# A change to a kernel

A Trainium2 kernel in raw Bass. Each change is traced through the code before it is run; then its result is given, and at the end why.

## The inputs

From the reference program:

~~~python
D_MODEL = 1024
BATCH = 1
SEQ = 256
DEPTH = 2
GRID_W = 64
N_MIXERS = 2
NORM_EPS = 1e-6
ROPE_THETA = 10000.0
RET_HEADS = 4
RET_DK = 256
RET_DV = 512
RET_QK = RET_HEADS * RET_DK
RET_V = RET_HEADS * RET_DV
RET_CHUNK = 128
ATT_HEADS = 8
ATT_KV_HEADS = 2
ATT_HD = 128
ATT_GROUP = ATT_HEADS // ATT_KV_HEADS
ATT_Q = ATT_HEADS * ATT_HD
ATT_KV = ATT_KV_HEADS * ATT_HD
Q_BLOCK = 128
D_FF = 2816
N_EXPERTS = 8
TOP_K = 2
D_FF_EXPERT = 3584
kernel_name = 'hybrid_retention_gqa_moe_adaln_encoder'
_drawn_inputs = setup_inputs
def setup_inputs(seed: int = 0) -> dict:
    key = jax.random.key(seed)
    ks = iter(jax.random.split(key, 40))
    D = D_MODEL
    def nrm(shape, scale):
        return jax.random.normal(next(ks), shape, jnp.float32) * scale
    def gain(n):
        return 1.0 + nrm((n,), 0.02)
    a = 5.0 + jnp.arange(RET_HEADS, dtype=jnp.float32)
    base_logit = jnp.log(2.0 ** a - 1.0)
    inp = {}
    inp['x'] = nrm((BATCH, SEQ, D), 1.0)
    inp['c'] = nrm((BATCH, D), 1.0)
    inp['l0_ada_w'] = nrm((D, 6 * D), 0.5 * D ** -0.5)
    inp['l0_ada_b'] = nrm((6 * D,), 0.01)
    inp['l0_norm1_g'] = gain(D)
    inp['l0_norm2_g'] = gain(D)
    inp['l0_ret_w_in'] = nrm((D, 2 * RET_QK + 2 * RET_V), D ** -0.5)
    inp['l0_ret_decay_logit'] = base_logit[None, :] + nrm((2, RET_HEADS), 0.01)
    inp['l0_ret_gn_g'] = gain(RET_V)
    inp['l0_ret_w_out'] = nrm((RET_V, D), RET_V ** -0.5)
    inp['l0_ffn_w_gate'] = nrm((D, D_FF), D ** -0.5)
    inp['l0_ffn_w_up'] = nrm((D, D_FF), D ** -0.5)
    inp['l0_ffn_w_down'] = nrm((D_FF, D), D_FF ** -0.5)
    inp['l1_ada_w'] = nrm((D, 6 * D), 0.5 * D ** -0.5)
    inp['l1_ada_b'] = nrm((6 * D,), 0.01)
    inp['l1_norm1_g'] = gain(D)
    inp['l1_norm2_g'] = gain(D)
    inp['l1_attn_w_qkv'] = nrm((D, ATT_Q + 2 * ATT_KV), D ** -0.5)
    inp['l1_attn_q_norm_g'] = gain(ATT_HD)
    inp['l1_attn_k_norm_g'] = gain(ATT_HD)
    inp['l1_attn_w_out'] = nrm((ATT_Q, D), ATT_Q ** -0.5)
    inp['l1_moe_w_router'] = nrm((D, N_EXPERTS), D ** -0.5)
    inp['l1_moe_b_router'] = nrm((N_EXPERTS,), 0.01)
    inp['l1_moe_w_gate'] = nrm((N_EXPERTS, D, D_FF_EXPERT), D ** -0.5)
    inp['l1_moe_w_up'] = nrm((N_EXPERTS, D, D_FF_EXPERT), D ** -0.5)
    inp['l1_moe_w_down'] = nrm((N_EXPERTS, D_FF_EXPERT, D), D_FF_EXPERT ** -0.5)
    inp['final_ada_w'] = nrm((D, 2 * D), 0.5 * D ** -0.5)
    inp['final_ada_b'] = nrm((2 * D,), 0.01)
    inp['final_norm_g'] = gain(D)
    return inp
def setup_inputs(seed=0):
    import zlib
    import numpy as np
    out = dict(_drawn_inputs(seed))
    spreads = {}
    factors = {'l0_ada_b': 3.97,
     'l0_norm1_g': 5.802,
     'l0_norm2_g': 5.995,
     'l0_ret_gn_g': 6.686,
     'l1_ada_b': 4.733,
     'l1_norm1_g': 8.0,
     'l1_norm2_g': 18.632,
     'l1_attn_q_norm_g': 8.0,
     'l1_attn_k_norm_g': 8.0,
     'l1_moe_b_router': 29.209,
     'final_ada_b': 4.39,
     'final_norm_g': 7.756}
    for name, (base, spread) in spreads.items():
        noise = np.random.default_rng([zlib.crc32(name.encode()), seed]).standard_normal(out[name].shape)
        drawn = base * np.exp(spread * noise) if base else spread * noise
        out[name] = jnp.asarray(drawn.astype(out[name].dtype))
    for name, factor in factors.items():
        out[name] = (out[name] * factor).astype(out[name].dtype)
    return out
~~~

## The kernel

This version passes the check below. Parts that the changes do not touch are left out, as marked.

~~~python
from contextlib import ExitStack
import numpy as np
import concourse.bass as bass
from concourse import mybir
P = 128
D = 1024
SEQ = 256
TT = SEQ // P
KT = D // P
GRID_W = 64
RH, RDK, RDV = 4, 256, 512
RQK, RV = RH * RDK, RH * RDV
W_IN = 2 * RQK + 2 * RV
AH, AKV, AHD = 8, 2, 128
QKV = (AH + 2 * AKV) * AHD
FF = 2816
E = 8
# ... lines 18 to 28 left out
RING = 6
HRING = 3
CB = 512
U_RET = 0
N_IN = W_IN // CB
U_ROUT = U_RET + 2 * N_IN
FCH = 256
N_FF = FF // FCH
U_FF = U_ROUT + 2 * (RV // CB)
U_QKV = U_FF + 3 * N_FF
U_AOUT = U_QKV + 2 * (QKV // CB)
U_MOE = U_AOUT + 2 * (D // CB)
# ... lines 41 to 43 left out
SLOTS = 128
N_TAB = 16
AC = 256
ARING = 2
V_PRE = 8
V_IN = 16
V_FIN = 8
V_FF = 20
V_AT = 4
# ... lines 53 to 55 left out
C_IOTA = C_TRI + P
# ... lines 57 to 60 left out
C_EPS = C_AS + TT * 2 * 32
C_N = C_EPS + 8
def shape_constants():
# ... lines 64 to 68 left out
    tok = np.arange(SEQ)
    pos = [(tok // GRID_W).astype(np.float32), (tok % GRID_W).astype(np.float32)]
    for n, cc, cs in ((64, C_RC, C_RS), (32, C_AC, C_AS)):
        fr = (np.float32(ROPE_THETA) ** (-np.arange(n, dtype=np.float32) * np.float32(2.0) / np.float32(2 * n))).astype(np.float32)
        for half in range(2):
# ... lines 74 to 87 left out
def encoder(nc, x, c, l0_ada_w, l0_ada_b, l0_norm1_g, l0_norm2_g, l0_ret_w_in, l0_ret_decay_logit,
# ... lines 89 to 93 left out
    with ctx:
        base = (nc.sbuf_base + 31) // 32 * 32
        top = [0]
        def at(name, shape, offset, dt=F32):
            return nc.alloc_sbuf_tensor_at(name, [P] + shape, dt, offset=base + 4 * offset)
        def sb(name, shape, dt=F32):
            o = top[0]
            n = int(np.prod(shape))
            top[0] = o + (n + 7) // 8 * 8
            return at(name, shape, o, dt)
        def sem(name):
            return ctx.enter_context(nc.semaphore(name))
# ... lines 106 to 111 left out
        mods = sb("mods", [2, 3, D])
        xs = sb("xs", [TT, D])
        h_at = top[0]
        hs = sb("hs", [TT, D])
# ... lines 116 to 121 left out
        cst = sb("cst", [C_N])
        ccol = sb("ccol", [KT])
        cact = sb("cact", [KT])
# ... lines 125 to 130 stand in the diff
        gstat = sb("gstat", [8, 6])
        gmv = sb("gmv", [8, 2])
        groot = sb("groot", [8])
        grstd = sb("grstd", [8])
        pos = sb("pos", [TT, 2 * E])
        comb = sb("comb", [TT, E])
        meta = sb("meta", [2 * N_TAB + 8], I32)
        R = top[0]
        KW = 256
        hT_hi = at("hT_hi", [KT, SEQ], R, F32R)
        hT_lo = at("hT_lo", [KT, SEQ], R + 8 * KW, F32R)
        proj = at("proj", [N_IN, TT, CB], R + 16 * KW)
        dec = at("dec", [2, TT * SEQ], R + 4 * KW)
        rqT = at("rqT", [2, 2, SEQ], R + 8 * KW)
        rkT = at("rkT", [2, 2, SEQ], R + 12 * KW)
# ... lines 146 to 152 stand in the diff
        faT_lo = at("faT_lo", [2, SEQ], R + 22 * KW, F32R)
        oT_hi = at("oT_hi", [AH, SEQ], R, F32R)
# ... lines 155 to 167 left out
        moe = at("moe", [TT, D], R + 8 * KW)
        hh = at("hh", [TT, D], R + 16 * KW, F32R)
        hl = at("hl", [TT, D], R + 24 * KW, F32R)
        pick = at("pick", [TT, SLOTS], R + 32 * KW, F32R)
# ... lines 172 to 174 left out
        eaT_hi = at("eaT_hi", [4, SLOTS], R + 38 * KW, F32R)
        eaT_lo = at("eaT_lo", [4, SLOTS], R + 40 * KW, F32R)
# ... lines 177 to 184 stand in the diff
        rflag = at("rflag", [4, 8], R + 56 * KW)
        brt = at("brt", [E], R + 57 * KW)
        assert base + 4 * (R + 64 * KW) <= nc.sbuf_usable_end, (base + 4 * (R + 64 * KW), nc.sbuf_usable_end)
        bank = ctx.enter_context(nc.psum_tensor("bank", [P, 8, 512], F32))
# ... lines 189 to 192 left out
        iota = cst[:, C_IOTA:C_IOTA + P]
        eps = cst[:, C_EPS:C_EPS + 1]
# ... lines 195 to 197 left out
        w_used = sem("w_used")
# ... lines 199 to 220 left out
        hT_done = sem("hT_done")
# ... lines 222 to 224 left out
        gate_done = sem("gate_done")
# ... lines 226 to 233 left out
        y_done = sem("y_done")
        st_done = sem("st_done")
        yraw_done = sem("yraw_done")
        mv_done = sem("mv_done")
        groot_done = sem("groot_done")
        gated = sem("gated")
# ... lines 240 to 245 stand in the diff
        f_silu = sem("f_silu")
        f_act = sem("f_act")
# ... lines 248 to 267 left out
        r_w = sem("r_w")
        r_mm = sem("r_mm")
        r_d = sem("r_d")
        r_e = sem("r_e")
        r_sel = sem("r_sel")
        r_rank = sem("r_rank")
# ... lines 274 to 276 left out
        m_zero = sem("m_zero")
        pick_done = sem("pick_done")
# ... lines 279 to 290 left out
        scat = sem("scat")
        moe_add = sem("moe_add")
# ... lines 293 to 305 left out
        def _(sp):
            sp.sem_inc(w_used, RING)
            sp.sem_inc(a_free[0], 1)
            sp.sem_inc(a_free[1], 1)
# ... lines 310 to 315 stand in the diff
                dst_ap = stage[:, b % RING, :].rearrange("p (k n) -> p k n", k=nk)
                for ks in (slice(0, nk // 2), slice(nk // 2, nk)):
                    sp.dma_start(dst_ap[:, ks, :], src[:, ks, :]).then_inc(w_load[b % RING], 16)
            def load_pair(b, k0, cols, more=0):
                sp.wait_ge(w_used, b + more + 1)
# ... lines 321 to 343 left out
            for k in range(8):
                n, kg = k // 4, k % 4
# ... lines 346 to 361 left out
            for k in range(6):
                n, kg = k // 2, k % 2
# ... lines 364 to 366 left out
            for k in range(4):
                n, kg = k // 2, k % 2
# ... lines 369 to 390 left out
            passes = sp.value_load(meta[0:1, 2 * N_TAB:2 * N_TAB + 1], min_val=E, max_val=E + 3)
# ... lines 392 to 399 left out
            def link(ins):
                n_link[0] += 1
                ins.then_inc(p_link, 1)
                pool.wait_ge(p_link, n_link[0])
# ... lines 404 to 470 left out
        def _(act):
            n_link = [0]
            def link(ins):
                n_link[0] += 1
                ins.then_inc(s_link, 1)
                act.wait_ge(s_link, n_link[0])
            def high(b, more=0, occ=0):
                act.wait_ge(w_load[b % RING], 32 * (b // RING + 1) + occ * 32)
                act.wait_ge(w_used, RING + b - HRING + 1 + more)
                nc.scalar.copy(hi[:, b % HRING, :], stage[:, b % RING, :]).then_inc(hi_done, 1)
            def ada_take(b, dst_ap, more=0):
                act.wait_ge(a_sum, ARING + b + 1 + more)
                nc.scalar.copy(dst_ap, bank[:, 3, (b % ARING) * AC:(b % ARING + 1) * AC]).then_inc(a_out, 1)
# ... lines 484 to 489 stand in the diff
                    nc.scalar.activation(hs[:, t, :], xs[:, t, :], ACT.Square, accum_out=ssq[:, t:t + 1]).then_inc(s_link, 1)
                n_link[0] += TT
                for t in range(TT):
                    act.wait_ge(s_link, n_link[0] - TT + 1 + t)
                    nc.scalar.activation(root[:, t:t + 1], ssq[:, t:t + 1], ACT.Sqrt, scale=1.0 / D, bias=eps).then_inc(root_done, 1)
# ... lines 495 to 522 left out
            def in_after(it, k, first):
                if k == 0 and not first:
                    ada_take(V_PRE + 2, mod_at(it * (4 * AC) - 4 * AC + (V_PRE + 2) * AC), it * 4 - 4)
                    take_chunk(1, it * 3 - 2)
                if k == 1 and not first:
                    ada_take(V_PRE + 3, mod_at(it * (4 * AC) - 4 * AC + (V_PRE + 3) * AC), it * 4 - 4)
                if k == 2 and not first:
                    take_chunk(2, it * 3 - 1)
                if k == 3:
                    ada_take(V_PRE, mod_at(it * (4 * AC) + V_PRE * AC), it * 4)
                if k == 4:
                    ada_take(V_PRE + 1, mod_at(it * (4 * AC) + (V_PRE + 1) * AC), it * 4)
                    take_chunk(0, it * 3)
            act.wait_ge(aux_in, 32)
            link(nc.scalar.activation(decexp[:, :], declog[:, :], ACT.Exp, scale=-1.0))
            nc.scalar.activation(decln[:, :], decexp[:, :], ACT.Ln, bias=1.0).then_inc(ln_done, 1)
            in_body(0, True, 3)
            with act.Fori(1, N_IN // 3) as it:
# ... lines 541 to 548 stand in the diff
                    act.wait_ge(sc_done, h - 1)
                nc.scalar.copy(rqT[:, h % 2], bank[:, 4, :].rearrange("p (k n) -> p k n", k=2)).then_inc(qT_done, 1)
# ... lines 551 to 565 stand in the diff
                for t in range(TT):
                    nc.scalar.copy(proj[:, 4 + h, t, :], bank[:, (7, 2)[t], :]).then_inc(yraw_done, 1)
            for h in range(RH):
# ... lines 569 to 577 stand in the diff
                nc.scalar.copy(yT_hi[:, 4 * h:4 * h + 4, t * P:(t + 1) * P],
                               bank[:, 4 + i % 4, :].rearrange("p (k n) -> p k n", k=4)).then_inc(yT_hi_done, 1)
            def fin_take(a):
                v = V_PRE + V_IN + a
                if a >= ARING:
                    act.wait_ge(row_out[a % ARING], 16 * (a // ARING))
                ada_take(v, finrow[:, v % ARING, :])
                act.wait_ge(a_out, ARING + v + 1)
                act.dma_start(fin_dram[0:1, a * AC:(a + 1) * AC], finrow[0:1, v % ARING, :]).then_inc(row_out[a % ARING], 16)
# ... lines 587 to 599 stand in the diff
                act.wait_ge(w_used, RING + U_FF + 2 if isinstance(cc, int) and cc == 0 else cc * 3 + (RING + U_FF + 1))
                act.wait_ge(f_act, cc)
                nc.scalar.activation(fsil[:, :, :], bank[:, 0:2, 0:FCH], ACT.Silu).then_inc(f_silu, 1)
            def f_high_act(cc):
                act.wait_ge(f_tr, cc + 1)
                nc.scalar.copy(faT_hi[:, :, :], bank[:, 2, :].rearrange("p (k n) -> p k n", k=2)).then_inc(f_hi, 1)
# ... lines 606 to 609 left out
            def f_chunk(it, q, pair):
                b = U_FF + 2 + 3 * q
                cc = it * 2 + 1 + q
# ... lines 613 to 624 left out
            f_silu_step(N_FF - 1)
# ... lines 626 to 634 stand in the diff
            def qkv_take(n):
                act.wait_ge(w_used, RING + U_QKV + 2 * n + 2)
# ... lines 637 to 657 left out
            def soft(h):
# ... lines 659 to 661 left out
                for t in range(TT):
                    ins = nc.scalar.activation(prob[:, h % 2, t, :], bank[:, 4 + h % 2, t * SEQ:(t + 1) * SEQ], ACT.Exp,
                                               bias=asm[:, h, 1, t:t + 1], scale=float(AHD) ** -0.5,
# ... lines 665 to 671 left out
            def o_take(h):
                act.wait_ge(at_o, h + 1)
                nc.scalar.copy(oT_hi[:, h, :], bank[:, h % 2, 0:SEQ]).then_inc(o_hi, 1)
            for h in range(AH + 2):
# ... lines 676 to 678 left out
                    pT_take(h - 1)
# ... lines 680 to 691 stand in the diff
            nc.scalar.activation(rsm[:, :, 5, 0:1], rsm[:, :, 4, 0:1], ACT.Exp).then_inc(r_e, 1)
            def take_gathered(w):
                act.wait_ge(gath, w * 2 + 1)
                nc.scalar.copy(hg_hi[:, :, :], bank[:, 6:8, :].rearrange("p b (k n) -> p (b k) n", k=4)).then_inc(hg_hi_done, 1)
# ... lines 696 to 737 left out
            passes = act.value_load(meta[0:1, 2 * N_TAB:2 * N_TAB + 1], min_val=E, max_val=E + 3)
# ... lines 739 to 748 left out
        def _(dve):
            n_link = [0]
            def link(ins):
                n_link[0] += 1
                ins.then_inc(v_link, 1)
                dve.wait_ge(v_link, n_link[0])
            def low(b, more=0):
                dve.wait_ge(hi_done, b + 1 + more)
                nc.vector.tensor_tensor(lo[:, b % RING, :], stage[:, b % RING, :],
                                        hi[:, b % HRING, :].bitcast(F32), ALU.subtract).then_inc(lo_done, 1)
            def ada(b, n, half=0):
# ... lines 760 to 763 left out
                for k in range(KT):
# ... lines 765 to 768 left out
                    if k < KT - 1:
                        ins.then_inc(a_step, 1)
                        dve.wait_ge(a_step, (KT - 1) * n + k + 1 + more * (KT - 1))
                    else:
# ... lines 773 to 785 stand in the diff
                    link(nc.vector.reciprocal(rstd[:, t:t + 1], root[:, t:t + 1]))
                    link(nc.vector.scalar_tensor_tensor(out=hs[:, t, :], in0=xs[:, t, :], scalar=rstd[:, t:t + 1],
                                                        in1=m[:, 1, :], op0=ALU.mult, op1=ALU.mult))
                    nc.vector.tensor_tensor(hs[:, t, :], hs[:, t, :], m[:, 0, :], ALU.add).then_inc(h_ready, 1)
            def low_T(s):
                for i in range(4):
                    dve.wait_ge(hT_hi_done, 4 * s + i + 1)
                    t, g = i // 2, i % 2
                    nc.vector.tensor_tensor(hT_lo[:, 4 * g:4 * g + 4, t * P:(t + 1) * P],
                                            bank[:, 4 + i, :].rearrange("p (k n) -> p k n", k=4),
                                            hT_hi[:, 4 * g:4 * g + 4, t * P:(t + 1) * P].bitcast(F32),
                                            ALU.subtract).then_inc(hT_done, 1)
            def residual(s, order, used):
# ... lines 799 to 812 stand in the diff
                if k:
                    low(U_RET + k, it * 6)
# ... lines 815 to 835 left out
            dve.wait_ge(w_used, RING + U_ROUT)
# ... lines 837 to 849 stand in the diff
                if h + 2 < RH:
# ... lines 851 to 869 stand in the diff
                h, t = i // 2, i % 2
                nc.vector.tensor_tensor(yT_lo[:, 4 * h:4 * h + 4, t * P:(t + 1) * P],
# ... lines 872 to 893 stand in the diff
                dve.wait_ge(f_tr, cc)
                nc.vector.tensor_tensor(fact[:, :, :], bank[:, 0:2, FCH:2 * FCH], fsil[:, :, :], ALU.mult).then_inc(f_act, 1)
            def f_low_act(cc):
# ... lines 897 to 903 stand in the diff
                    b = U_FF + 2 + 3 * q
                    cc = it * 2 + 1 + q
                    low(b, it * 6)
# ... lines 907 to 914 left out
                f_pair(it)
# ... lines 916 to 928 stand in the diff
            dve.wait_ge(aux_in, 80)
# ... lines 930 to 958 left out
            def o_low(h):
                dve.wait_ge(o_hi, h + 1)
                nc.vector.tensor_tensor(oT_lo[:, h, :], bank[:, h % 2, 0:SEQ], oT_hi[:, h, :].bitcast(F32),
                                        ALU.subtract).then_inc(o_lo, 1)
            for h in range(AH + 2):
                if h < AH:
                    row_max(h)
                    row_norm(h)
# ... lines 967 to 1015 stand in the diff
            link(nc.vector.tensor_tensor(rflag[q0, 2, :], rflag[q0, 0, :], rflag[q0, 1, :], ALU.mult))
            link(nc.vector.max(rflag[q0, 3, :], rflag[q0, 2, :]))
            link(nc.vector.tensor_copy(rtab[q0, 0:E], cst[q0, C_IOTA:C_IOTA + E]))
            link(nc.vector.tensor_copy(rtab[q0, N_TAB:N_TAB + E], cst[q0, C_IOTA:C_IOTA + E]))
            link(nc.vector.tensor_scalar(rtab[q0, E:N_TAB], rflag[q0, 3, :], -1.0, float(N_TAB), ALU.mult, ALU.add))
            link(nc.vector.tensor_scalar(rtab[q0, E:N_TAB], rtab[q0, E:N_TAB], float(E - 1), None, ALU.min))
            link(nc.vector.tensor_scalar(rtab[q0, N_TAB + E:2 * N_TAB], rtab[q0, E:N_TAB], float(E), None, ALU.add))
# ... lines 1023 to 1028 stand in the diff
                    ins = nc.vector.tensor_scalar(pick[:, t, :], iota, pos[:, t, col], None, ALU.is_equal)
                ins.then_inc(pick_done, 1)
# ... lines 1031 to 1033 left out
            def e_mul(n, used):
                dve.wait_ge(w_used, used)
                dve.wait_ge(e_silu, n + 1)
                dve.wait_ge(e_tr, n)
                nc.vector.tensor_tensor(eact[:, :], bank[:, 1, :], esil[:, :], ALU.mult).then_inc(e_act, 1)
            def e_low_act(n):
# ... lines 1040 to 1047 stand in the diff
                dve.wait_ge(dn_hi_done, n)
                nc.vector.tensor_tensor(dn_lo[:, :], bank[:, 4:6, :].rearrange("p b n -> p (b n)"),
                                        dn_hi[:, :].bitcast(F32), ALU.subtract).then_inc(dn_done, 1)
            def add(scats, e):
                dve.wait_ge(m_zero, 1)
                for t in range(TT):
                    dve.wait_ge(scat, scats[t])
                    nc.vector.scalar_tensor_tensor(out=moe[:, t, :],
                                                   in0=bank[:, (2, 4)[t]:(4, 6)[t], :].rearrange("p b n -> p (b n)"),
                                                   scalar=comb[:, t, e], in1=moe[:, t, :],
                                                   op0=ALU.mult, op1=ALU.add).then_inc(moe_add, 1)
            def item(w, first, before, col):
                m = w * UNITS_ITEM
                if not first:
                    low(U_MOE, m)
                    low(U_MOE + 1, m)
                    low_down(w)
# ... lines 1065 to 1071 stand in the diff
                    b = U_MOE + 4
                    n = w * N_EC + j
# ... lines 1074 to 1090 left out
            passes = dve.value_load(meta[0:1, 2 * N_TAB:2 * N_TAB + 1], min_val=E, max_val=E + 3)
            with dve.Fori(1, passes) as w:
# ... lines 1093 to 1109 stand in the diff
            def ada_whole(b, cb):
                s = b % ARING
                pe.wait_ge(a_load[s], 32 * (b // ARING + 1))
                pe.wait_ge(a_out, ARING + b)
# ... lines 1114 to 1133 left out
            def three(dst_ap, a_hi, a_lo, w_hi, w_lo, first, last):
                mm(dst_ap, a_hi, w_hi, start=first, stop=False)
                mm(dst_ap, a_hi, w_lo, start=False, stop=False)
                return mm(dst_ap, a_lo, w_hi, start=False, stop=last)
            def unit(b, nk, more=0):
                pe.wait_ge(lo_done, b + 1 + more)
# ... lines 1140 to 1154 stand in the diff
                if v % 2:
                    ada_whole(v, cb0)
# ... lines 1157 to 1207 left out
                    turn_qk(h + 1)
                values(h)
            for i in range(8):
                h, t = i // 2, i % 2
                pe.wait_ge(gated, i + 1)
                if i >= 4:
                    pe.wait_ge(yT_done, i - 3)
                for k in range(4):
                    ins = nc.tensor.transpose(bank[:, 4 + i % 4, k * P:(k + 1) * P], proj[:, 8 + h, t, k * P:(k + 1) * P], ident)
                ins.then_inc(y_tr, 1)
            pe.wait_ge(yT_done, 8)
            v = V_PRE + V_IN
# ... lines 1220 to 1235 stand in the diff
                    for t in range(TT):
                        ins = nc.tensor.transpose(bank[:, 2, k * SEQ + t * P:k * SEQ + (t + 1) * P],
                                                  fact[:, t, k * P:(k + 1) * P], ident)
                ins.then_inc(f_tr, 1)
            def f_down(b, more, cc, first, last):
                pe.wait_ge(f_lo, cc + 1)
                h, l = unit(b, 2, more)
                for t in range(TT):
                    for n in range(2):
                        for k in range(2):
# ... lines 1246 to 1251 stand in the diff
                pe.wait_ge(a_out, ARING + V0 + more)
# ... lines 1253 to 1259 stand in the diff
                f_down(b + 2, more, cc - 1, first, False)
                sum_pair(a)
# ... lines 1262 to 1264 left out
            with pe.Fori(1, (N_FF - 1) // 2) as it:
                for q in range(2):
                    f_chunk(U_FF + 2 + 3 * q, it * 6, it * 2 + 1 + q, False, it * 4 + 2 * q)
# ... lines 1268 to 1278 stand in the diff
            for i in range(5):
                if i == 0:
# ... lines 1281 to 1322 left out
                    a_values(h - 2)
            pe.wait_ge(o_lo, AH)
# ... lines 1325 to 1339 stand in the diff
            mm(bank[:, 2, 8:16], tri, rsm[:, 1, 8, :], start=True, stop=False)
            mm(bank[:, 2, 8:16], ones, rsm[:, 0, 8, :], start=False, stop=True)
            mm(bank[:, 2, 16:24], ones, rsm[:, 0, 8, :], start=True, stop=False)
            mm(bank[:, 2, 16:24], ones, rsm[:, 1, 8, :], start=False, stop=True).then_inc(r_rank, 1)
# ... lines 1344 to 1392 left out
            def item(w, first):
# ... lines 1394 to 1397 left out
                if not first:
                    scatter(w)
# ... lines 1400 to 1406 stand in the diff
                e_turn(w * N_EC + 1)
                with pe.Fori(2, N_EC) as j:
# ... lines 1409 to 1418 left out
            passes = pe.value_load(meta[0:1, 2 * N_TAB:2 * N_TAB + 1], min_val=E, max_val=E + 3)
# ... lines 1420 to 1441 left out
~~~

## The check

Each version is built for the chip and then run in the instruction-level simulator with its race detector on. The run must end, and the outputs must be finite and agree with the reference within bounds. A version can fail by a data race, a semaphore race, a deadlock, NaN or inf, wrong values, a read of memory that it has not written, or a refusal by the build. The simulator fills memory that was never written with NaN and refuses most reads of bytes that still belong to an earlier tile.

## Change 1, to the kernel above

~~~diff
--- before.py
+++ after.py
@@ -125,6 +125,7 @@
         ssq = sb("ssq", [TT])
         root = sb("root", [TT])
         rstd = sb("rstd", [TT])
+        warm = sb("warm", [8])
         declog = sb("declog", [2 * RH])
         decexp = sb("decexp", [2 * RH])
         decln = sb("decln", [2 * RH])
@@ -146,7 +147,7 @@
         yT_hi = at("yT_hi", [2 * KT, SEQ], R + 16 * KW, F32R)
         yT_lo = at("yT_lo", [2 * KT, SEQ], R + 32 * KW, F32R)
         cb0 = at("cb0", [KT, P], R + 60 * KW)
-        finrow = at("finrow", [ARING, AC], R)
+        finrow = at("finrow", [ARING, AC], R + 62 * KW)
         fsil = at("fsil", [TT, FCH], R + 16 * KW)
         fact = at("fact", [TT, FCH], R + 18 * KW)
         faT_hi = at("faT_hi", [2, SEQ], R + 20 * KW, F32R)
@@ -177,8 +178,7 @@
         dn_hi = at("dn_hi", [D], R + 42 * KW, F32R)
         dn_lo = at("dn_lo", [D], R + 46 * KW, F32R)
         wr = at("wr", [KT, E], R + 50 * KW)
-        wr_hi = at("wr_hi", [KT, E], R + 51 * KW, F32R)
-        wr_lo = at("wr_lo", [KT, E], R + 52 * KW, F32R)
+        wr_hl = at("wr_hl", [KT, 2 * E], R + 51 * KW, F32R)
         rsm = at("rsm", [TT, 10, 8], R + 53 * KW)
         ridx = at("ridx", [TT, 8], R + 54 * KW, U32)
         rtab = at("rtab", [2 * N_TAB + 8], R + 55 * KW)
@@ -240,6 +240,7 @@
         y_tr = sem("y_tr")
         yT_hi_done = sem("yT_hi_done")
         yT_done = sem("yT_done")
+        t0_done = sem("t0_done")
         resid = sem("resid")
         row_out = [sem(f"row_out{i}") for i in range(ARING)]
         row_in = sem("row_in")
@@ -310,6 +311,8 @@
             sp.sem_inc(a_sum, ARING)
             sp.sem_inc(a_out, ARING)
             sp.sem_inc(proj_out, 3)
+            sp.sem_inc(moe_add, TT)
+            sp.sem_inc(scat, 1)
             def load(b, src, more=0):
                 sp.wait_ge(w_used, b + more + 1)
                 nk = src.shape[1]
@@ -484,6 +487,7 @@
             def mod_at(col):
                 return mods[:, :, :, :].rearrange("p a b d -> p (a b d)")[:, bass.ds(col, AC)]
             def norm(s, after=(0, 0)):
+                nc.scalar.activation(warm[:, s:s + 1], eps, ACT.Sqrt)
                 for t in range(TT):
                     if after[t]:
                         act.wait_ge(resid, after[t])
@@ -541,8 +545,11 @@
                 in_body(it, False)
             last = N_IN // 3
             for k in range(3):
+                if k == 2:
+                    in_after(last, k, False)
                 high(U_ROUT + k)
-                in_after(last, k, False)
+                if k < 2:
+                    in_after(last, k, False)
             def q_take(h):
                 act.wait_ge(qk_tr, 2 * h + 1)
                 if h >= 2:
@@ -551,15 +558,19 @@
             def decay(h):
                 act.wait_ge(arg_done, h + 1)
                 nc.scalar.activation(dec[:, h % 2], dec[:, h % 2], ACT.Exp, scale=-1.0).then_inc(dec_done, 1)
+            def g_roots(half):
+                act.wait_ge(mv_done, half + 1)
+                i = slice(4 * half, 4 * half + 4)
+                nc.scalar.activation(groot[:, i], gmv[:, i, 1], ACT.Sqrt, bias=eps).then_inc(groot_done, 1)
             q_take(0)
             decay(0)
             decay(1)
+            q_take(1)
             for h in range(RH):
                 g = proj[:, 8 + h, :, :]
                 if h == 0:
                     act.wait_ge(proj_out, 3 + N_IN)
                 nc.scalar.activation(g, g, ACT.Silu).then_inc(sg_done, 1)
-            q_take(1)
             def y_take(h):
                 act.wait_ge(y_done, 2 * h + 2)
                 act.wait_ge(st_done, 2 * h + 2)
@@ -569,9 +580,10 @@
                 y_take(h)
                 if h + 2 < RH:
                     decay(h + 2)
+                    if h == 1:
+                        g_roots(0)
                     q_take(h + 2)
-            act.wait_ge(mv_done, 1)
-            nc.scalar.activation(groot[:, :], gmv[:, :, 1], ACT.Sqrt, bias=eps).then_inc(groot_done, 1)
+            g_roots(1)
             for i in range(8):
                 act.wait_ge(y_tr, i + 1)
                 h, t = i // 2, i % 2
@@ -587,13 +599,12 @@
             for k in range(3, 8):
                 high(U_ROUT + k)
                 fin_take(k - 3)
-            for a in range(5, 8):
-                fin_take(a)
-            for r in row_out:
-                act.wait_ge(r, 16 * V_FIN // ARING)
+            high(U_FF)
+            fin_take(5)
+            fin_take(6)
+            high(U_FF + 1)
+            fin_take(7)
             norm(1, (3, 4))
-            high(U_FF)
-            high(U_FF + 1)
             high_T(1)
             V0 = V_PRE + V_IN + V_FIN
             def f_silu_step(cc):
@@ -626,9 +637,9 @@
             high(U_QKV - 1)
             take_pair((V_FF - 2) * AC, V_FF - 2)
             f_high_act(N_FF - 1)
-            norm(2, (6, 8))
             high(U_QKV)
             high(U_QKV + 1)
+            norm(2, (6, 8))
             high_T(2)
             high(U_QKV + 2)
             V1 = V0 + V_FF
@@ -680,12 +691,15 @@
                 if h >= 2:
                     o_take(h - 2)
             high(U_AOUT + 3)
+            high(U_MOE)
+            high(U_MOE + 1)
             norm(3, (11, 12))
-            for k in range(3):
-                high(U_MOE + k)
             high_T(3)
             act.wait_ge(r_in, 32)
-            nc.scalar.copy(wr_hi[:, :, :], wr[:, :, :]).then_inc(r_w, 1)
+            for k in range(KT):
+                ins = nc.scalar.copy(wr_hl[:, k, 0:E], wr[:, k, :])
+            ins.then_inc(r_w, 1)
+            high(U_MOE + 2)
             for t in range(TT):
                 nc.scalar.copy(hh[:, t, :], hs[:, t, :]).then_inc(hh_done, 1)
             act.wait_ge(r_d, 1)
@@ -773,13 +787,15 @@
                         ins.then_inc(a_acc, 1)
                 dve.wait_ge(a_acc, n + 1 + more)
                 dve.sem_inc(a_free[s], 1)
-            def norm(s, took):
+            def scale(s, took):
                 m = mods[:, s % 2]
                 dve.wait_ge(g_in, 16 * (s + 1))
                 if took:
                     dve.wait_ge(a_out, ARING + took)
                 nc.vector.scalar_tensor_tensor(out=m[:, 1, :], in0=m[:, 1, :], scalar=1.0, in1=normg[:, :],
                                                op0=ALU.add, op1=ALU.mult).then_inc(scale_done, 1)
+            def norm(s):
+                m = mods[:, s % 2]
                 dve.wait_ge(scale_done, s + 1)
                 for t in range(TT):
                     dve.wait_ge(root_done, 2 * s + t + 1)
@@ -799,14 +815,18 @@
                 m = mods[:, s % 2, 2]
                 for (n, t, src), u in zip(order, used):
                     cols = slice(n * CB, (n + 1) * CB)
-                    dve.wait_ge(w_used, RING + u)
+                    if u is None:
+                        dve.wait_ge(t0_done, s + 1)
+                    else:
+                        dve.wait_ge(w_used, RING + u)
                     link(nc.vector.tensor_tensor(hs[:, t, cols], src, m[:, cols], ALU.mult))
                     nc.vector.tensor_tensor(xs[:, t, cols], xs[:, t, cols], hs[:, t, cols], ALU.add).then_inc(resid, 1)
             dve.wait_ge(c_act, 1)
             for v in range(0, V_PRE, 2):
                 ada(v, v // 2)
             dve.wait_ge(x_in, 16)
-            norm(0, V_PRE)
+            scale(0, V_PRE)
+            norm(0)
             low(U_RET)
             low_T(0)
             def in_step(it, k):
@@ -837,13 +857,35 @@
             decay_arg(0)
             k_take(0)
             decay_arg(1)
-            low(U_ROUT)
             k_take(1)
+            def variances(half):
+                dve.wait_ge(st_done, 4 * half + 4)
+                for i in range(4 * half, 4 * half + 4):
+                    ins = nc.vector.bn_aggr(gmv[:, i, :], gstat[:, i, :])
+                ins.then_inc(mv_done, 1)
+            def g_rstd(half):
+                dve.wait_ge(groot_done, half + 1)
+                i = slice(4 * half, 4 * half + 4)
+                link(nc.vector.reciprocal(grstd[:, i], groot[:, i]))
+            def gate(i):
+                h, t = i // 2, i % 2
+                dve.wait_ge(yraw_done, i + 1)
+                dve.wait_ge(gate_done, i + 1)
+                y, g = proj[:, 4 + h, t, :], proj[:, 8 + h, t, :]
+                link(nc.vector.tensor_scalar(y, y, gmv[:, i, 0:1], grstd[:, i:i + 1], ALU.subtract, ALU.mult))
+                nc.vector.tensor_tensor(g, y, g, ALU.mult).then_inc(gated, 1)
             for h in range(RH):
                 dve.wait_ge(sc_done, h + 1)
                 dve.wait_ge(dec_done, h + 1)
                 nc.vector.scalar_tensor_tensor(out=dec[:, h % 2], in0=bank[:, 6, :], scalar=float(RDK) ** -0.5,
                                                in1=dec[:, h % 2], op0=ALU.mult, op1=ALU.mult).then_inc(s_done, 1)
+                if h == 0:
+                    low(U_ROUT)
+                if h == 2:
+                    g_rstd(0)
+                if h >= 2:
+                    gate(2 * h - 4)
+                    gate(2 * h - 3)
                 for t in range(TT):
                     dve.wait_ge(y_done, 2 * h + t + 1)
                     nc.vector.bn_stats(gstat[:, 2 * h + t, :], bank[:, (7, 2)[t], :]).then_inc(st_done, 1)
@@ -851,19 +893,9 @@
                     decay_arg(h + 2)
                     low(U_ROUT + 1 + h)
                     k_take(h + 2)
-            dve.wait_ge(st_done, 2 * RH)
-            for i in range(8):
-                ins = nc.vector.bn_aggr(gmv[:, i, :], gstat[:, i, :])
-            ins.then_inc(mv_done, 1)
-            dve.wait_ge(groot_done, 1)
-            link(nc.vector.reciprocal(grstd[:, :], groot[:, :]))
-            dve.wait_ge(yraw_done, 2 * RH)
-            dve.wait_ge(gate_done, 2 * RH)
-            def gate(i):
-                h, t = i // 2, i % 2
-                y, g = proj[:, 4 + h, t, :], proj[:, 8 + h, t, :]
-                link(nc.vector.tensor_scalar(y, y, gmv[:, i, 0:1], grstd[:, i:i + 1], ALU.subtract, ALU.mult))
-                nc.vector.tensor_tensor(g, y, g, ALU.mult).then_inc(gated, 1)
+                if h == 1:
+                    variances(0)
+            variances(1)
             def low_y(i):
                 dve.wait_ge(yT_hi_done, i + 1)
                 dve.wait_ge(gated, 2 * (i // 2) + 2)
@@ -872,22 +904,24 @@
                                         bank[:, 4 + i % 4, :].rearrange("p (k n) -> p k n", k=4),
                                         yT_hi[:, 4 * h:4 * h + 4, t * P:(t + 1) * P].bitcast(F32),
                                         ALU.subtract).then_inc(yT_done, 1)
-            gate(0)
-            gate(1)
             for i in range(8):
-                if i + 2 < 8:
-                    gate(i + 2)
+                if i == 1:
+                    g_rstd(1)
+                if i + 3 >= 4 and i + 3 < 8:
+                    gate(i + 3)
                 low_y(i)
             v = V_PRE + V_IN
             for k in range(8):
                 if k >= 3:
                     low(U_ROUT + k)
                 ada(v + k, V_PRE // 2 + V_IN + k)
+            scale(1, V_PRE + V_IN)
+            low(U_FF)
+            low(U_FF + 1)
             residual(0, [(0, 0, bank[:, 0, :]), (0, 1, bank[:, 1, :]), (1, 0, bank[:, 6, :]), (1, 1, bank[:, 7, :])],
-                     [U_FF - 4] * 2 + [U_FF] * 2)
+                     [U_FF - 4] * 2 + [None, U_FF])
             V0 = V_PRE + V_IN + V_FIN
-            norm(1, V_PRE + V_IN)
-            low(U_FF)
+            norm(1)
             low_T(1)
             def f_mul(cc):
                 dve.wait_ge(f_silu, cc + 1)
@@ -897,7 +931,6 @@
                 dve.wait_ge(f_hi, cc + 1)
                 nc.vector.tensor_tensor(faT_lo[:, :, :], bank[:, 2, :].rearrange("p (k n) -> p k n", k=2),
                                         faT_hi[:, :, :].bitcast(F32), ALU.subtract).then_inc(f_lo, 1)
-            low(U_FF + 1)
             N0 = V_PRE // 2 + V_IN + V_FIN
             def f_pair(it):
                 for q in range(2):
@@ -916,13 +949,15 @@
             f_mul(N_FF - 1)
             low(U_QKV - 1)
             f_low_act(N_FF - 1)
+            V1 = V0 + V_FF
+            scale(2, V1)
+            low(U_QKV)
+            low(U_QKV + 1)
             residual(1, [(0, 0, bank[:, 4, :]), (1, 0, bank[:, 5, :]), (0, 1, bank[:, 6, :]), (1, 1, bank[:, 7, :])],
-                     [U_QKV] * 4)
-            V1 = V0 + V_FF
-            norm(2, V1)
-            low(U_QKV)
+                     [None] * 2 + [U_QKV] * 2)
+            norm(2)
             low_T(2)
-            for k in range(1, 6):
+            for k in range(2, 6):
                 low(U_QKV + k)
             low(U_AOUT)
             dve.wait_ge(qkv_out, 3)
@@ -967,49 +1002,50 @@
                 if h >= 2:
                     o_low(h - 2)
             low(U_AOUT + 3)
+            scale(3, V1 + V_AT)
+            low(U_MOE)
+            low(U_MOE + 1)
             residual(2, [(0, 0, bank[:, 0, :]), (0, 1, bank[:, 1, :]), (1, 0, bank[:, 6, :]), (1, 1, bank[:, 7, :])],
-                     [U_MOE - 2] * 2 + [U_MOE] * 2)
-            norm(3, V1 + V_AT)
-            low(U_MOE)
+                     [U_MOE - 2] * 2 + [None, U_MOE])
+            norm(3)
             low_T(3)
             dve.wait_ge(r_w, 1)
-            nc.vector.tensor_tensor(wr_lo[:, :, :], wr[:, :, :], wr_hi[:, :, :].bitcast(F32), ALU.subtract).then_inc(r_w, 1)
-            for k in range(1, 3):
-                low(U_MOE + k)
+            nc.vector.tensor_tensor(wr_hl[:, :, E:2 * E], wr[:, :, :], wr_hl[:, :, 0:E].bitcast(F32), ALU.subtract).then_inc(r_w, 1)
+            low(U_MOE + 2)
             for t in range(TT):
                 dve.wait_ge(hh_done, t + 1)
                 nc.vector.tensor_tensor(hl[:, t, :], hs[:, t, :], hh[:, t, :].bitcast(F32), ALU.subtract).then_inc(hl_done, 1)
             io8 = iota[:, 0:8]
             dve.wait_ge(r_mm, 1)
+            both = rsm[:, :, 0, :]
+            link(nc.vector.tensor_tensor(both, bank[:, 0:2, 0:E], brt[:, :].unsqueeze(1).to_broadcast([P, TT, E]), ALU.add))
+            link(nc.vector.tensor_tensor(both, bank[:, 0:2, E:2 * E], both, ALU.add))
+            for step in range(4):
+                for t in range(TT):
+                    r = rsm[:, t]
+                    if step == 0:
+                        ins = nc.vector.max(r[:, 1, :], r[:, 0, :])
+                    if step == 1:
+                        ins = nc.vector.max_index(ridx[:, t, :], r[:, 1, :], r[:, 0, :])
+                    if step == 2:
+                        ins = nc.vector.tensor_copy(r[:, 2, :], ridx[:, t, :])
+                    if step == 3:
+                        nc.vector.tensor_scalar(r[:, 6, :], io8, r[:, 2, 0:1], None, ALU.is_equal)
+                        ins = nc.vector.tensor_scalar(r[:, 7, :], io8, r[:, 2, 1:2], None, ALU.is_equal)
+                link(ins)
+            nc.vector.tensor_tensor(rsm[:, :, 8, :], rsm[:, :, 6, :], rsm[:, :, 7, :], ALU.add).then_inc(r_sel, 1)
+            nc.vector.tensor_tensor(rsm[:, :, 4, 0:1], rsm[:, :, 1, 1:2], rsm[:, :, 1, 0:1], ALU.subtract).then_inc(r_d, 1)
+            nc.vector.memset(moe[:, :, :], 0.0).then_inc(m_zero, 1)
+            dve.wait_ge(r_rank, 1)
+            dve.wait_ge(r_sel, 1)
+            ranks = bank[:, 2, 0:16].rearrange("p (t e) -> p t e", t=TT)
+            link(nc.vector.scalar_tensor_tensor(out=rsm[:, :, 3, :], in0=ranks, scalar=1000.0,
+                                                in1=rsm[:, :, 8, :], op0=ALU.add, op1=ALU.mult))
+            link(nc.vector.tensor_scalar(pos[:, :, 0:E], rsm[:, :, 3, :], -1000.0, None, ALU.add))
+            nc.vector.tensor_scalar(pos[:, :, E:2 * E], rsm[:, :, 3, :], -1000.0 - SLOTS, None, ALU.add)
             for t in range(TT):
-                r = rsm[:, t]
-                link(nc.vector.tensor_tensor(r[:, 0, :], bank[:, t, 0:E], brt[:, :], ALU.add))
-                link(nc.vector.max(r[:, 1, :], r[:, 0, :]))
-                link(nc.vector.max_index(ridx[:, t, :], r[:, 1, :], r[:, 0, :]))
-                link(nc.vector.tensor_copy(r[:, 2, :], ridx[:, t, :]))
-                nc.vector.tensor_scalar(r[:, 6, :], io8, r[:, 2, 0:1], None, ALU.is_equal)
-                nc.vector.tensor_scalar(r[:, 7, :], io8, r[:, 2, 1:2], None, ALU.is_equal)
-                link(nc.vector.tensor_tensor(r[:, 4, 0:1], r[:, 1, 1:2], r[:, 1, 0:1], ALU.subtract))
-            nc.vector.nop().then_inc(r_d, 1)
-            for t in range(TT):
-                link(nc.vector.tensor_tensor(rsm[:, t, 8, :], rsm[:, t, 6, :], rsm[:, t, 7, :], ALU.add))
-            dve.nop().then_inc(r_sel, 1)
-            dve.wait_ge(r_e, 1)
-            for t in range(TT):
-                r = rsm[:, t]
-                link(nc.vector.tensor_scalar(r[:, 5, 1:2], r[:, 5, 0:1], 1.0, None, ALU.add))
-                link(nc.vector.reciprocal(r[:, 5, 2:3], r[:, 5, 1:2]))
-                link(nc.vector.tensor_tensor(r[:, 5, 3:4], r[:, 5, 0:1], r[:, 5, 2:3], ALU.mult))
-                link(nc.vector.tensor_scalar(r[:, 9, :], r[:, 7, :], r[:, 5, 3:4], None, ALU.mult))
-                link(nc.vector.scalar_tensor_tensor(out=comb[:, t, :], in0=r[:, 6, :], scalar=r[:, 5, 2:3],
-                                                    in1=r[:, 9, :], op0=ALU.mult, op1=ALU.add))
-            dve.wait_ge(r_rank, 1)
-            for t in range(TT):
-                r = rsm[:, t]
-                link(nc.vector.scalar_tensor_tensor(out=r[:, 3, :], in0=bank[:, 2, t * 8:t * 8 + 8], scalar=1000.0,
-                                                    in1=r[:, 8, :], op0=ALU.add, op1=ALU.mult))
-                link(nc.vector.tensor_scalar(pos[:, t, 0:E], r[:, 3, :], -1000.0, None, ALU.add))
-                link(nc.vector.tensor_scalar(pos[:, t, E:2 * E], r[:, 3, :], -1000.0 - SLOTS, None, ALU.add))
+                ins = nc.vector.tensor_scalar(pick[:, t, :], iota, pos[:, t, 0:1], None, ALU.is_equal)
+            ins.then_inc(pick_done, 1)
             q0 = slice(0, 1)
             link(nc.vector.tensor_scalar(rflag[q0, 0, :], bank[q0, 2, 16:24], float(SLOTS), None, ALU.is_gt))
             link(nc.vector.tensor_scalar(rflag[q0, 1, :], cst[q0, C_IOTA:C_IOTA + 8], -1.0, float(N_TAB), ALU.mult, ALU.add))
@@ -1023,6 +1059,15 @@
             link(nc.vector.tensor_reduce(rtab[q0, 2 * N_TAB:2 * N_TAB + 1], rflag[q0, 0, :], AX.X, ALU.add))
             link(nc.vector.tensor_scalar(rtab[q0, 2 * N_TAB:2 * N_TAB + 1], rtab[q0, 2 * N_TAB:2 * N_TAB + 1], float(E), None, ALU.add))
             nc.vector.tensor_copy(meta[q0, 0:2 * N_TAB + 1], rtab[q0, 0:2 * N_TAB + 1]).then_inc(r_meta, 1)
+            dve.wait_ge(r_e, 1)
+            for t in range(TT):
+                r = rsm[:, t]
+                link(nc.vector.tensor_scalar(r[:, 5, 1:2], r[:, 5, 0:1], 1.0, None, ALU.add))
+                link(nc.vector.reciprocal(r[:, 5, 2:3], r[:, 5, 1:2]))
+                link(nc.vector.tensor_tensor(r[:, 5, 3:4], r[:, 5, 0:1], r[:, 5, 2:3], ALU.mult))
+                link(nc.vector.tensor_scalar(r[:, 9, :], r[:, 7, :], r[:, 5, 3:4], None, ALU.mult))
+                link(nc.vector.scalar_tensor_tensor(out=comb[:, t, :], in0=r[:, 6, :], scalar=r[:, 5, 2:3],
+                                                    in1=r[:, 9, :], op0=ALU.mult, op1=ALU.add))
             def choose(w, col):
                 dve.wait_ge(put_tr, w)
                 for t in range(TT):
@@ -1040,8 +1085,6 @@
                 dve.wait_ge(e_hi, n + 1)
                 nc.vector.tensor_tensor(eaT_lo[:, :, :], bank[:, 2, :].rearrange("p (k n) -> p k n", k=4),
                                         eaT_hi[:, :, :].bitcast(F32), ALU.subtract).then_inc(e_lo, 1)
-            choose(0, slice(0, 1))
-            nc.vector.memset(moe[:, :, :], 0.0).then_inc(m_zero, 1)
             low_gathered(0)
             dve.wait_ge(r_meta, 1)
             def low_down(n):
@@ -1065,7 +1108,7 @@
                     low(U_MOE + 2, m)
                 low(U_MOE + 3, m)
                 if not first:
-                    add((w * 2 - 1, w * 2), before)
+                    add((w * TT, w * TT + 1), before)
                 choose(w + 1, col)
                 def chunk(j, up):
                     jm = m + j * 6 - 6
@@ -1093,17 +1136,24 @@
                 before = dve.value_load(meta[0:1, bass.ds(w - 1, 1)], min_val=0, max_val=E - 1)
                 col = dve.value_load(meta[0:1, bass.ds(w + N_TAB + 1, 1)], min_val=0, max_val=2 * E - 1)
                 item(w, False, bass.ds(before, 1), bass.ds(col, 1))
+            m = mods[:, 1, 2]
+            dve.wait_ge(row_in, 32)
+            scale(4, 0)
+            dve.wait_ge(moe_add, passes * TT)
+            for t in range(TT):
+                link(nc.vector.tensor_tensor(moe[:, t, :], moe[:, t, :], m, ALU.mult))
+                link(nc.vector.tensor_tensor(xs[:, t, :], xs[:, t, :], moe[:, t, :], ALU.add))
             low_down(passes)
             last = dve.value_load(meta[0:1, bass.ds(passes - 1, 1)], min_val=0, max_val=E - 1)
-            add((passes * 2, passes * 2), bass.ds(last, 1))
-            dve.wait_ge(moe_add, passes * 2)
-            m = mods[:, 1, 2]
             for t in range(TT):
-                link(nc.vector.tensor_tensor(hs[:, t, :], moe[:, t, :], m, ALU.mult))
+                dve.wait_ge(scat, passes * TT + t)
+                link(nc.vector.scalar_tensor_tensor(out=hs[:, t, :],
+                                                    in0=bank[:, (2, 4)[t]:(4, 6)[t], :].rearrange("p b n -> p (b n)"),
+                                                    scalar=comb[:, t, bass.ds(last, 1)], in1=m,
+                                                    op0=ALU.mult, op1=ALU.mult))
                 nc.vector.tensor_tensor(xs[:, t, :], xs[:, t, :], hs[:, t, :], ALU.add).then_inc(resid, 2)
-            dve.wait_ge(row_in, 32)
             dve.wait_ge(resid, 16)
-            norm(4, 0)
+            norm(4)
         @block.tensor
         def _(pe):
             mm = nc.tensor.matmul
@@ -1140,15 +1190,18 @@
                 h = hi[:, b % HRING, :].rearrange("p (k n) -> p k n", k=nk)
                 l = lo[:, b % RING, :].rearrange("p (k n) -> p k n", k=nk)
                 return h, l
-            def product(b, more, nk, k0, lhs_hi, lhs_lo, dsts, first, last):
+            def product(b, more, nk, k0, lhs_hi, lhs_lo, dsts, first, last, hT_from=None, tell=False):
                 h, l = unit(b, nk, more)
                 for t, dst_ap in enumerate(dsts):
+                    if hT_from is not None:
+                        pe.wait_ge(hT_done, 4 * hT_from + 2 * t + k0 // 4 + 1)
                     for k in range(nk):
                         tok = slice(t * P, (t + 1) * P)
                         ins = three(dst_ap, lhs_hi[:, k0 + k, tok], lhs_lo[:, k0 + k, tok], h[:, k, :], l[:, k, :],
                                     first and k == 0, last and k == nk - 1)
+                    if tell and t == 0:
+                        ins.then_inc(t0_done, 1)
                 ins.then_inc(w_used, 1)
-                return ins
             pe.wait_ge(const_in, 16)
             pe.wait_ge(cb_done, 1)
             for v in range(V_PRE):
@@ -1220,16 +1273,15 @@
             OUT = [(0, 1), (6, 7)]
             for k in range(8):
                 n, kg = k // 4, k % 4
-                ins = product(U_ROUT + k, 0, 4, 4 * kg, yT_hi, yT_lo, [bank[:, OUT[n][t], :] for t in range(TT)],
-                              kg == 0, kg == 3)
+                product(U_ROUT + k, 0, 4, 4 * kg, yT_hi, yT_lo, [bank[:, OUT[n][t], :] for t in range(TT)],
+                        kg == 0, kg == 3, tell=(k == 7))
                 ada_sum(v + k, V_PRE // 2 + V_IN + k)
             V0 = V_PRE + V_IN + V_FIN
             turn(1)
-            pe.wait_ge(hT_done, 8)
-            def f_gate_up(b, more, cc):
+            def f_gate_up(b, more, cc, hT_from=None):
                 pe.wait_ge(f_act, cc)
                 for j in range(2):
-                    product(b + j, more, 4, 4 * j, hT_hi, hT_lo, [bank[:, t, :] for t in range(TT)], j == 0, j == 1)
+                    product(b + j, more, 4, 4 * j, hT_hi, hT_lo, [bank[:, t, :] for t in range(TT)], j == 0, j == 1, hT_from)
             def f_turn(cc):
                 pe.wait_ge(f_act, cc + 1)
                 for k in range(2):
@@ -1246,6 +1298,8 @@
                             tok, cols = slice(t * P, (t + 1) * P), slice(n * CB, (n + 1) * CB)
                             ins = three(bank[:, 4 + 2 * t + n, :], faT_hi[:, k, tok], faT_lo[:, k, tok],
                                         h[:, k, cols], l[:, k, cols], first and k == 0, last and k == 1)
+                    if last and t == 0:
+                        ins.then_inc(t0_done, 1)
                 ins.then_inc(w_used, 1)
             def sum_pair(more):
                 pe.wait_ge(a_acc, N0 + 2 + more)
@@ -1253,7 +1307,7 @@
                 mm(bank[:, 3, 0:AC], ones, ada_acc[:, 0, :], start=True, stop=True)
                 mm(bank[:, 3, AC:2 * AC], ones, ada_acc[:, 1, :], start=True, stop=True).then_inc(a_sum, 2)
             N0 = V_PRE // 2 + V_IN + V_FIN
-            f_gate_up(U_FF, 0, 0)
+            f_gate_up(U_FF, 0, 0, 1)
             f_turn(0)
             def f_chunk(b, more, cc, first, a):
                 f_gate_up(b, more, cc)
@@ -1268,11 +1322,10 @@
             f_down(U_QKV - 1, 0, N_FF - 1, False, True)
             V1 = V0 + V_FF
             turn(2)
-            pe.wait_ge(hT_done, 12)
             for k in range(6):
                 n, kg = k // 2, k % 2
                 product(U_QKV + k, 0, 4, 4 * kg, hT_hi, hT_lo, [bank[:, PAIRS[n][t], :] for t in range(TT)],
-                        kg == 0, kg == 1)
+                        kg == 0, kg == 1, 2 if k < 2 else None)
             pe.wait_ge(cb_done, 2)
             for a in range(V_AT):
                 ada_whole(V1 + a, cb1)
@@ -1325,15 +1378,15 @@
             for k in range(4):
                 n, kg = k // 2, k % 2
                 product(U_AOUT + k, 0, 4, 4 * kg, oT_hi, oT_lo, [bank[:, OUT[n][t], :] for t in range(TT)],
-                        kg == 0, kg == 1)
+                        kg == 0, kg == 1, tell=(k == 3))
             turn(3)
             pe.wait_ge(hT_done, 16)
             pe.wait_ge(r_w, 2)
             for t in range(TT):
                 tok = slice(t * P, (t + 1) * P)
                 for k in range(KT):
-                    three(bank[:, t, 0:E], hT_hi[:, k, tok], hT_lo[:, k, tok], wr_hi[:, k, :], wr_lo[:, k, :], k == 0, False)
-                    ins = mm(bank[:, t, 0:E], hT_lo[:, k, tok], wr_lo[:, k, :], start=False, stop=(k == KT - 1))
+                    mm(bank[:, t, 0:2 * E], hT_hi[:, k, tok], wr_hl[:, k, :], start=(k == 0), stop=False)
+                    ins = mm(bank[:, t, 0:2 * E], hT_lo[:, k, tok], wr_hl[:, k, :], start=False, stop=(k == KT - 1))
             ins.then_inc(r_mm, 1)
             pe.wait_ge(r_sel, 1)
             mm(bank[:, 2, 0:8], tri, rsm[:, 0, 8, :], start=True, stop=True)
@@ -1400,7 +1453,7 @@
                 turn_pick(w)
                 e_half(U_MOE, 1, m)
                 if not first:
-                    pe.wait_ge(moe_add, w * 2)
+                    pe.wait_ge(moe_add, w * TT + TT)
                 e_turn(w * N_EC)
                 e_gate_up(U_MOE + 4, m, w * N_EC + 1)
                 e_down_step(U_MOE + 8, m, w * N_EC, True, False)
~~~

### Trace

1. Hunks in order.
- `warm` is a new 8-element buffer. `finrow` moves from R to R+62·KW. `wr_hi` and `wr_lo` merge into `wr_hl`, [8,16]. `t0_done` is new.
- SP pre-increments `moe_add` by 2 and `scat` by 1.
- ACT: a warm Sqrt in `norm`; the `high`/`in_after` order changes; `q_take(1)` moves ahead of the Silus; `g_roots` is split into halves; the `row_out` waits go; `high(U_FF)`, `high(U_QKV)` and `high(U_MOE)` come earlier; the router weight copy is rewritten.
- DVE: `scale` is split from `norm`; `residual` may wait on `t0_done`; `variances`, `g_rstd` and `gate` move into the retention loop; the router is reordered; the last expert add is folded into the residual.
- PE: `hT_from`, `tell`, `t0_done` in `f_down`, a 16-column router product, a new `moe_add` threshold.

2. `finrow`. It holds 2·256 = 512 elements, R+62·KW to R+64·KW, which is the end of the asserted region. `cb0` (1024 elements from R+60·KW) and `proj[:, 11, 1]` lie on the same bytes. Is either still live? The `cb0` reader printed is `ada_whole(v, cb0)`, under `if v % 2` in the V_PRE loop, before projections reach chunk 11. `proj[:, 11, 1]` is last read by the transpose for i = 7; ACT waits `y_tr` 8 before any `fin_take`. This closes. Row reuse is held by `row_out[a % ARING], 16 * (a // ARING)`. The reader of `fin_dram` is left out.

3. `warm`. `norm(0..4)` writes columns 0 to 4 of 8, and nothing reads them. The operand `eps` needs the constant load before `norm(0)`; ACT's lines before that call are left out, so nothing is drawn from it.

4. ACT before `norm(1)`. U_FF = U_ROUT+8. `high(U_FF)` needs `w_used` RING+U_FF-2, so unit U_ROUT+5 is used. `high(U_FF + 1)` needs U_ROUT+6. Between them come `fin_take(5)` and `fin_take(6)`, needing sums 5 and 6, which PE issues after products 5 and 6. `fin_take(7)` follows product 7, whose `low` DVE issues in its k loop. No cycle forms.

5. `t0_done`. Increments: product k = 7 of ROUT, `f_down` with `last`, product k = 3 of AOUT. `residual(s)` waits s+1, so 1, 2, 3. In residual 0 the `None` entry is bank 6 (t = 0, n = 1), complete at the tick; in the rest of that product PE writes bank 7 only. In residual 1 the entries are banks 4 and 5, which are `4 + 2 * t + n` for t = 0. In residual 2 it is bank 6 again. All three match.

6. `hT_from`. The wait is 4s + 2t + k0//4 + 1. `low_T` ticks 4s+i+1 with i = 2t+g. For s = 1: 5 and 7 at j = 0, 6 and 8 at j = 1. Equal. PE writes banks 0 and 1 there while DVE reads banks 4 to 7. `PAIRS` for QKV is left out.

7. Retention, the rest of the cycle question. DVE h = 1 ends with `variances(0)`, giving `mv_done` 1. ACT h = 1 does `decay(3)`, then `g_roots(0)`, then `q_take(3)`. DVE h = 2 needs `dec_done` 3, from ACT h = 0, then `groot_done` 1. These advance without a cycle on the printed order.

8. Retention gates. The removed block held `dve.wait_ge(st_done, 2 * RH)` and `dve.wait_ge(yraw_done, 2 * RH)` before the first `gate`. Now `gate(i)` waits only `yraw_done, i + 1`, and gates 0 and 1 run in DVE iteration 2, gates 2 and 3 in iteration 3, before that iteration's `bn_stats`. Which consumer of `gated` relied on the old waits?
PE, after `values(3)`, runs
`pe.wait_ge(gated, i + 1)`, for i ≥ 4 also `pe.wait_ge(yT_done, i - 3)`, then transposes into `bank[:, 4 + i % 4, ...]`.
So i = 0, 1, 2, 3 write banks 4, 5, 6, 7.

9. Banks taken one at a time. Bank 4 held q transposes, copied out by `q_take(3)`, whose result the scores use. Bank 6 held scores(3), read by DVE's `scalar_tensor_tensor` before `gate(2)` on its queue; i = 2 needs `gated` 3, the tick of `gate(2)`, so that read is ordered ahead.
Bank 7 is `(7, 2)[t]` for t = 0, the retention output. For h = 3 its readers are DVE `nc.vector.bn_stats(gstat[:, 2 * h + t, :], bank[:, (7, 2)[t], :])` after `y_done` 7, and ACT `y_take(3)`, which waits `y_done` 8 and `st_done` 8 and then copies `bank[:, 7, :]` to `proj[:, 7, 0, :]`.

10. Does `gated` 4 follow either read? `gate(3)` is issued in DVE iteration 3 ahead of `bn_stats` for index 6. Its needs are `yraw_done` 4 and `gate_done` 4. `yraw_done` 4 comes from `y_take(1)`. So `gated` reaches 4 with `st_done` at 6 and `yraw_done` at no more than 6. After `values(3)`, PE meets `gated` 1 to 4 with no tie to `st_done` 7 or `yraw_done` 7. The lines from `values(h)` to the transposes are printed, and no other wait stands there; a wait before `values(3)` cannot cover reads of what `values(3)` itself writes.

11. Does time save it in practice? ACT starts its bank 7 copy only after `bn_stats` on bank 2 has finished, which itself follows PE's last `values(3)` matmul. Meanwhile PE needs only twelve transposes before i = 3. PE's write and ACT's read of bank 7 are therefore unordered and close in time. The Trainium skill's PSUM page says that two engines on one bank and quadrant at once raise a collision, and its rule is to semaphore-guard PSUM by bank and quadrant. Before the change, `gated` 1 came after `yraw_done` 8, which covered both reads.

12. Remaining gates. After the loop gates 4 to 7 run at i = 1 to 4; `low_y(4)` needs `gated` 6, ticked at i = 2, and `low_y(6)` needs 8, ticked at i = 4. No hang.

13. Router. `wr_hl` columns 0:8 come from ACT, 8:16 from DVE after `r_w` 1; PE waits `r_w` 2. The two 16-column products give all four hi/lo terms, and both halves are added. `moe` overlies `hT_lo`, but its memset follows `r_mm` 1, the last read of `hT_lo`. The inlined first pick reads `pos[:, :, 0:E]`, which is linked.

14. Expert counts. `moe_add` starts at 2 and gains 2 for each add. At item w it reaches 2w+2, PE's threshold `w * TT + TT`. Before the tail it is 2·passes, as waited. `scat` starts at 1, so scatter number w gives 2w and 2w+1, and the last pair is passes·2 and passes·2+1. `resid` is 12 + 4 = 16. All agree.

15. Weighing. One fault is established: PE's transpose for i = 3 overwrites bank 7 with no order after DVE's `bn_stats` and ACT's `y_take(3)` of head 3. It lies in the first layer, before the other altered parts, and the missing order does not depend on the schedule. Wrong values would be its consequence, but the race detector should meet the unordered accesses first. The forecast is a data race on PSUM bank 7.

Verdict before the run: it fails with a data race (chance of passing: 5 in 100).

### Result

The version failed with a data race.

~~~text
PsumBankConflict: PSUM bank conflict (core 0): PE WRITE(bank) and the earlier DVE READ(bank) both use PSUM bank 7, partitions 0-31, and nothing orders them: the earlier instruction is DVE instruction #234 and engine PE is only synchronized with DVE instructions through #233.
Prior Instruction I-2384 : DVE BNStats wait:S[y_done]>=7 out=[dt.float32@gstat_73_set+36:[[48, 128], [1, 6]]] in=[dt.float32@bank_set+3584:[[4096, 128], [1, 512]]]  update:S[st_done]++1
Current Instruction I-4011 :  PE Matmult wait:S[gated]>=4 out=[dt.float32@bank_set+3584:[[4096, 128], [1, 128]]] in=[dt.float32@cst_63_set:[[1288, 128], [1, 128]], dt.float32@proj_82_set+9728:[[12288, 128], [1, 128]]] start_tensor_calc=True stop_tensor_calc=True is_transpose=True tile_size=(128, 128) tile_position=(0, 0) 
~~~

## Trying a fix

Steps 9 and 10 found this fault: the `PE WRITE(bank)` waiting `gated` 4 is the i = 3 transpose into bank 7, and the unordered `DVE READ(bank)` is head 3's `bn_stats` (`y_done` 7). A repair must also cover `y_take(3)`; `yraw_done` 8 covers both.

~~~diff
--- before.py
+++ after.py
@@ -1264,4 +1264,6 @@
                 h, t = i // 2, i % 2
                 pe.wait_ge(gated, i + 1)
+                if i == 3:
+                    pe.wait_ge(yraw_done, 2 * RH)
                 if i >= 4:
                     pe.wait_ge(yT_done, i - 3)
~~~

ACT `y_take(3)` waits `st_done` 8 before its copies, so `yraw_done` 8 orders both reads of bank 7 ahead of the write. Neither these reads nor ACT's copies need a transpose, so no cycle forms, and the early gates stay. The total of `yraw_done` is exactly 8. The main risk is a second fault behind the first: `gate_done`, `PAIRS` and the later users of the bytes now under `finrow` rest on left-out lines. Chance of passing: 83 in 100.

The patched version passed the check.

The pass confirms that `yraw_done` 8 at i = 3 orders both bank 7 reads, through ACT's own wait on `st_done` 8; it was not run on a chip. The patch cures the fault. `yraw_done` 7 would cover bank 7, so the transpose group for i = 3, the fourth, also gives up its overlap with head 3's bank 2 copy. The forecast's "need a transpose" holds only for this loop: head 3's reads need its q and k transposes.

## Why change 1 failed

An engine may write a PSUM bank only once semaphores order the write after every other engine's earlier accesses to the quadrants that it writes. It applies here because the transpose for i = 3 writes bank 4 + 3 = 7, which held head 3's output. Before the change, DVE's `dve.wait_ge(st_done, 2 * RH)` and `dve.wait_ge(yraw_done, 2 * RH)` stood ahead of every gate, so the first tick of `gated` covered both readers.

A chip would be exposed too (not run). The Trainium skill's PSUM page says that unsynchronised engines on one bank and quadrant are not arbitrated, and that a collision raises an error and mostly gives the reader wrong data.

The trace in hindsight. The forecast was right, by the right cause, and step 10 decided it. One clause is false: step 15 places the fault "before the other altered parts", but the warm Sqrt of `norm(0)`, the new `high`/`in_after` order and the moved `q_take(1)` all run before it; the verdict does not rest on that clause. Step 8's "waits only" leaves out `gate_done, i + 1`, which step 10 supplies.

Step 9 says "Banks taken one at a time" but leaves out bank 5. The patched version adds no wait for i = 1, and passes, so that doubt is settled in the simulator. Steps 2 to 7 and 12 to 14 are borne out in the same way. Steps 2, 3 and 6 declared left-out lines. Step 14's `scat` count rests on the unprinted body of `scatter`, and step 9's bank 4 order on the unprinted scores.

To carry over. When a block is split so that its first ticks come earlier, list the waits that stood before the old first tick, and check each consumer of that semaphore for memory, PSUM banks included, whose earlier accesses only those waits had covered.
